# A change to a kernel

A Trainium2 kernel in Tile. Each change is traced through the code before it is run; then its result is given, and at the end why.

## The inputs

From the reference program:

~~~python
D_MODEL = 1024
BATCH = 1
SEQ = 1024
DEPTH = 2
N_MIXERS = 2
CONV_WIDTH = 31
POOL_WINDOWS = (2, 4, 8, 16)
N_POOL_GROUPS = len(POOL_WINDOWS)
POOL_GROUP_DIM = D_MODEL // N_POOL_GROUPS
D_FF = ((8 * D_MODEL // 3 + 255) // 256) * 256
N_ADA = 6
EPS = 1e-6
N_CONV_LAYERS = (DEPTH + 1) // 2
N_POOL_LAYERS = DEPTH // 2
kernel_name = "hybrid_conformer_conv_multiscale_pool_trunk"
_drawn_inputs = setup_inputs
def setup_inputs(seed: int = 0) -> dict:
    key = jax.random.key(seed)
    ks = iter(jax.random.split(key, 32))
    D, F = D_MODEL, D_FF
    nrm = lambda shape, s: jax.random.normal(next(ks), shape, jnp.float32) * s
    return {
        "x": nrm((BATCH, SEQ, D), 1.0),
        "c": nrm((BATCH, D), 1.0),
        "ada_w": nrm((DEPTH, D, N_ADA * D), 0.5 * D ** -0.5),
        "ada_b": nrm((DEPTH, N_ADA * D), 0.01),
        "norm_mix_g": 1.0 + nrm((DEPTH, D), 0.02),
        "norm_ffn_g": 1.0 + nrm((DEPTH, D), 0.02),
        "conv_w1": nrm((N_CONV_LAYERS, D, 2 * D), D ** -0.5),
        "conv_b1": nrm((N_CONV_LAYERS, 2 * D), 0.01),
        "conv_wdw": nrm((N_CONV_LAYERS, CONV_WIDTH, D), CONV_WIDTH ** -0.5),
        "conv_bdw": nrm((N_CONV_LAYERS, D), 0.01),
        "conv_ln_g": 1.0 + nrm((N_CONV_LAYERS, D), 0.02),
        "conv_ln_b": nrm((N_CONV_LAYERS, D), 0.01),
        "conv_w2": nrm((N_CONV_LAYERS, D, D), D ** -0.5),
        "conv_b2": nrm((N_CONV_LAYERS, D), 0.01),
        "pool_w": nrm((N_POOL_LAYERS, N_POOL_GROUPS, POOL_GROUP_DIM, POOL_GROUP_DIM), POOL_GROUP_DIM ** -0.5),
        "pool_ls": 1.0 + nrm((N_POOL_LAYERS, D), 0.02),
        "ffn_w_gate": nrm((DEPTH, D, F), D ** -0.5),
        "ffn_w_up": nrm((DEPTH, D, F), D ** -0.5),
        "ffn_w_down": nrm((DEPTH, F, D), F ** -0.5),
        "final_g": 1.0 + nrm((D,), 0.02),
    }
def setup_inputs(seed=0):
    import zlib
    import numpy as np
    out = dict(_drawn_inputs(seed))
    spreads = {}
    factors = {'ada_b': 2.817,
     'norm_mix_g': 3.078,
     'norm_ffn_g': 2.879,
     'conv_b1': 8.0,
     'conv_bdw': 5.308,
     'conv_ln_g': 3.871,
     'conv_ln_b': 8.0,
     'conv_b2': 5.964,
     'pool_ls': 4.758,
     'final_g': 2.836}
    for name, (base, spread) in spreads.items():
        noise = np.random.default_rng([zlib.crc32(name.encode()), seed]).standard_normal(out[name].shape)
        drawn = base * np.exp(spread * noise) if base else spread * noise
        out[name] = __import__('jax').numpy.asarray(drawn.astype(out[name].dtype))
    for name, factor in factors.items():
        out[name] = (out[name] * factor).astype(out[name].dtype)
    return out
~~~

## The kernel

This version passes the check below. Parts that the changes do not touch are left out, as marked.

~~~python
import math
from contextlib import ExitStack, contextmanager
import concourse.bass as bass
import concourse.tile as tile
from concourse import mybir
from concourse.masks import make_identity
from concourse._compat import with_exitstack
F32 = mybir.dt.float32
F32R = mybir.dt.float32r
I32 = mybir.dt.int32
AF = mybir.ActivationFunctionType
ALU = mybir.AluOpType
MUL, ADD, SUB = ALU.mult, ALU.add, ALU.subtract
P = 128
D = 1024
S = 1024
KT = D // P
F = 2816
NF = F // P
DEPTH = 2
CW = 31
HALO = CW - 1
WINDOWS = (2, 4, 8, 16)
PHALO = max(WINDOWS) - 1
ALIGN = 32
EPS = 1e-6
CHUNKS = ((0, 512), (512, 512))
CENTRED = (0, 2, 3, 1, 5, 6, 4, 7)
ENDS = ((0, 256), (256, 256))
GROUP = 2
W_BUFS = 9
RAW_BUFS = 4
ADA_BUFS = 2
BANKS = 6
FIRST = 4
SHARED = (5, 6)
PHASED = (7,)
PH = 4
SHIFTS = 8
# ... lines 40 to 51 stand in the diff
PREPARED = 120
PLAIN, UNTIL = 4, 18
WHOLE = 8
GATE_SLOTS = (6, 9, 12, 14, 17, 19, 22, 24)
T2_AT, T3_AT = ((0, 1), (0, 1), (1, 0), (0, 1)), ((1, 0), (1, 0), (0, 1), (1, 0))
TURNED = ((27,), (22, 25, 26, 29))
UP_SLOTS = (3, 6, 9, 11, 14, 17, 20, 23)
OUT_AT = 5
DELAY = {"stats": 2.75, "spread": 1.5}
DELAY_FIRST = {"stats": 2.75, "spread": 2.6}
DELAY_AMONG = {"stats": 2.75, "spread": 4.2}
DELAY_BEHIND = {"stats": 8, "spread": 4}
_COLS = {}
_n = 0
for _name, _w in (
    ("ada_b", DEPTH * 6 * KT), ("norm_mix_g", DEPTH * KT), ("norm_ffn_g", DEPTH * KT),
    ("conv_b1", 2 * KT), ("conv_bdw", KT), ("conv_ln_g", KT), ("conv_ln_b", KT), ("conv_b2", KT),
    ("c", KT), ("pool_ls", KT), ("final_g", KT), ("conv_wdw", CW * KT),
):
    _COLS[_name] = _n
    _n += _w
NVEC = _n
class Chunk:
    def __init__(self, i):
        self.i = i
        self.t0, self.n = CHUNKS[i]
        self.width = HALO + self.n
        self.made = 0
PRICES = {
    "V": {"": (0.07, 0.00104, 0.06)},
    "G": {"": (0.15, 0.0021, 0.06), "tensor_scalar": (0.2, 0.0009, 0.06), "memset": (0.06, 0.0, 0.0), "tensor_copy": (0.2, 0.0, 0.0)},
    "S": {"": (0.1, 0.00083, 0.09)},
}
class Engine:
    def __init__(self, eng, key, clock, prices, order):
        self.eng, self.key, self.clock, self.prices, self.order = eng, key, clock, prices, order
        self.spent = 0.0
    def price(self, name, n, scalars=0):
        fixed, each, scalar = self.prices.get(name, self.prices[""])
        return fixed + n * each + scalars * scalar
    def __getattr__(self, name):
        def issue(out, *args, **kw):
            n = math.prod(out.shape[1:])
            scalars = sum(1 for a in (*args, *kw.values()) if n > 1 and hasattr(a, "shape") and a.shape[-1] == 1)
            cost = self.price(name, n, scalars)
            self.clock[self.key] = max(self.clock[self.key], self.clock["PE"]) + cost
            self.spent += cost
            self.last = self.order(getattr(self.eng, name)(out, *args, **kw))
            return self.last
        return issue
@with_exitstack
def trunk(ctx, tc, xT, c, vec, ada, adan, w1, w2, wgu, wdn, wpl, wph, out):
    nc = tc.nc
    ctx.enter_context(tc.manual_schedule(engines={mybir.EngineType.PE}))
    clock = {"PE": 0.0, "V": 0.0, "G": 0.0, "S": 0.0}
    V_ = Engine(nc.vector, "V", clock, PRICES["V"], lambda i: order(i))
    G_ = Engine(nc.gpsimd, "G", clock, PRICES["G"], lambda i: order(i))
    S_ = Engine(nc.scalar, "S", clock, PRICES["S"], lambda i: order(i))
    engines = {"V": V_, "G": G_, "S": S_}
    last_mm, fixed = [None], [0.0025]
    synced = mybir.DependencyInfo(mybir.DependencyClass.Sync, mybir.DependencyReason.DATA)
    behind = [False]
    edge = mybir.DependencyInfo(mybir.DependencyClass.NoSync, mybir.DependencyReason.DATA)
    def matmul(out, lhsT, rhs, start, stop, **kw):
        n = out.shape[-1]
        clock["PE"] += n / 2400 * (1 if rhs.dtype == F32R else 4) + fixed[0]
        last_mm[0] = nc.tensor.matmul(out, lhsT, rhs, start=start, stop=stop, **kw).ins.name
    def order(ins):
        if behind[0] and last_mm[0] is not None:
            tc.add_manual_dep(ins.ins, last_mm[0], edge, reason="behind the products")
        return ins
    class Dma:
        def dma_start(self, *a):
            return order(nc.sync.dma_start(*a))
    sync = Dma()
    last_load = [None]
    def load_next(dst, src):
        d = nc.sync.dma_start(dst, src)
        if last_load[0] is not None:
            tc.add_manual_dep(d.ins, last_load[0], edge, reason="loads in order")
# ... lines 132 to 137 left out
    slots = ctx.enter_context(tc.tile_pool(name="slots", bufs=2 * KT))
    wts = ctx.enter_context(tc.tile_pool(name="wts", bufs=W_BUFS))
    raws = ctx.enter_context(tc.tile_pool(name="raws", bufs=RAW_BUFS))
    tmp = ctx.enter_context(tc.tile_pool(name="tmp", bufs=2))
    ps = ctx.enter_context(tc.tile_pool(name="ps", bufs=BANKS, space=bass.MemoryType.PSUM))
# ... lines 143 to 154 left out
        before = {k: engines[k].spent for k in "VG"}
# ... lines 156 to 181 left out
    class Task:
# ... lines 183 to 186 left out
        def step(self, e):
            if e != "V" or self.done or clock["PE"] < self.until and not forced[0]:
                return False
            try:
                if self.mark is None:
                    self.mark = clock["PE"] - V_.spent
                said = next(self.gen)
                if said == "wait":
                    return False
                if said in LOAD:
                    self.until = clock["PE"] + LOAD[said]
                    if said == "mean":
# ... lines 199 to 208 left out
    def slot(ch, name, dt=F32R):
        return slots.tile([P, ch.n], dt, tag=f"s{ch.i}", name=nm(name))
# ... lines 211 to 218 left out
    def bank(name):
        return ps.tile([P, 512], F32, tag="mm", name=nm(name))
    def spare_bank(name):
        return ps.tile([P, 512], F32, tag="ca", name=nm(name), bufs=2)
    alt = [0]
    def output(name, spread):
        if spread:
            alt[0] += 1
            if alt[0] % 4 == 0:
                return spare_bank(name)
        return bank(name)
# ... lines 230 to 236 left out
        return raws.tile([P, D], dt, tag="wide", name=nm(name), bufs=1)
# ... lines 238 to 242 left out
    crow = raws.tile([P, D], F32, tag="raw", name="crow")[0:1]
# ... lines 244 to 271 left out
        w = raws.tile([P, D], F32, tag="ada", name=nm("adaw"), bufs=ADA_BUFS)
        sync.dma_start(w, src)
        return w
    def ada_task(l, js):
        def gen():
            todo = [(j, k) for j in js for k in range(KT)]
            ws = [ada_load(ada[(l * 6 + j) * KT + k]) for j, k in todo[:ADA_BUFS]]
            for i, (j, k) in enumerate(todo):
                yield "next" if lax[0] else "slow"
# ... lines 281 to 302 left out
            eng.tensor_tensor(dst, dst, V(g, lk, n), op=MUL)
        elif j in (2, 5):
            dst = (gate_m if j == 2 else gate_f)[:, lk : lk + n]
            eng.tensor_scalar(dst, m, 1.0, None, op0=ADD)
            if j == 2 and l % 2 == 1:
                eng.tensor_tensor(dst, dst, V("pool_ls", k, n), op=MUL)
    Q = D // 4
    def ada_columns(js):
        todo = [(j, k) for j in js for k in range(KT)]
        src = lambda j, k: adan[k, :, (j - 2) * D : (j - 1) * D]
        ws = [ada_load(src(*t)) for t in todo[:ADA_BUFS]]
        rows, done = None, iter(())
        for i, (j, k) in enumerate(todo):
            if i % ADA_BUFS == 0:
                yield "late" if i == 0 else "second" if i == ADA_BUFS else "load"
                next(done, None)
                if k == 0:
                    acc = bank("ada")
                if rows is not None:
                    done, rows = columns_done(j - 1, rows, acc[:, Q : Q + KT]), None
                    next(done)
            w = ws.pop(0)
            for g in range(4):
                matmul(acc[32 * g : 32 * g + 32, :Q], ccols[:, k, :], w[:, g * Q : g * Q + Q], start=k == 0, stop=k == KT - 1)
            clock["PE"] -= 1.3
            if i % ADA_BUFS == ADA_BUFS - 1:
                ws += [ada_load(src(*t)) for t in todo[i + 1 : i + 1 + ADA_BUFS]]
            if k == KT - 1:
                rows = tmp.tile([P, Q], F32, tag="rows", name=nm("rows"), bufs=1)
                S_.copy(rows, acc[:, :Q])
                if hold[0] is not None:
                    tc.add_manual_dep(S_.last.ins, st["silu"], edge, reason="behind the gate")
        held_back.append((j, rows))
    held_back = []
    def columns_done(j, rows, cols):
        for h in range(2):
            matmul(cols[:, 4 * h : 4 * h + 4], rows[:, h * P : h * P + P], quarters, start=True, stop=True)
        yield
        m = mod[:, j * KT : (j + 1) * KT]
        V_.tensor_tensor(m.rearrange("p (q h) -> p q h", h=2), cols[:, :KT].rearrange("p (h q) -> p q h", h=2),
                         V("ada_b", j * KT, KT).rearrange("p (q h) -> p q h", h=2), op=ADD)
        ada_gains(0, j, 0, KT, G_)
        ada_done.add((0, j))
    def shift(l, j, k):
        b = (l * 6 + j) * KT + k
        return mod[:, b : b + 1]
    copies, hold = [], [None]
    scaled_taps = []
    def copied(ins):
        copies.append(ins)
        if hold[0] is not None:
            tc.add_manual_dep(ins, hold[0], edge, reason="behind the squares")
    def load_weight(src, n=D, load=nc.sync.dma_start, summed=False, low=None):
        raw = raws.tile([P, D], F32, tag="raw", name=nm("raw"))[:, :n]
        as_src = lambda t: t if len(src.shape) == 2 else t.rearrange("p (a b) -> p a b", a=src.shape[1])
        load(as_src(raw), src)
        hi, lo = (wts.tile([P, D], F32R, tag="w", name=nm("w"))[:, :n] for _ in range(2))
        S_.copy(hi, raw)
        copied(S_.last.ins)
        if summed:
            S_.activation(lo, raw, AF.Copy, scale=-1.0)
            copied(S_.last.ins)
            order(nc.gpsimd.dma_start(as_src(lo), src, accum_op=ADD))
            clock["G"] = max(clock["G"], clock["PE"]) + 1.0
            return hi, lo
        (low or either(n)).tensor_tensor(lo, raw, hi.bitcast(F32), op=SUB)
        return hi, lo
    def products(out, wt, k, act, first, last, o=0, n=None):
        wk = slice(k * P, (k + 1) * P)
        for i, (wp, a) in enumerate(((0, 0), (0, 1), (1, 0))):
            cols = act[a][:, o : o + n] if n else act[a]
            matmul(out, wt[wp][:, wk], cols, start=first and i == 0, stop=last and i == 2)
    def rsqrt(v, y, t):
        V_.tensor_scalar(y.bitcast(I32), v.bitcast(I32), 1, None, op0=ALU.logical_shift_right)
        V_.tensor_scalar(y.bitcast(I32), y.bitcast(I32), -1, 0x5F3759DF, op0=MUL, op1=ADD)
        yield
        for _ in range(3):
            V_.tensor_tensor(t, v, y, op=MUL)
            yield
            V_.scalar_tensor_tensor(t, t, -0.5, y, op0=MUL, op1=MUL)
            yield
            V_.scalar_tensor_tensor(y, t, 1.5, y, op0=ADD, op1=MUL)
            yield
    def warm(count):
        if count:
            idle = spare_bank("idle")
            for _ in range(count):
                matmul(idle[:, :P], ones, ones, start=True, stop=True)
    def mean_rsqrt(acc, n, keep=False, tag="col1", warmed=0, more=(), cover=(int, int, int)):
        count = n // P
        yield "stats"
        b = bank("var")
        parts = (acc, *more)
        cover[0]()
        for j, part in enumerate(parts):
            for i in range(count):
                matmul(b[:, i : i + 1], part[:, i * P : (i + 1) * P], ones[:, 0:1], start=not more or i + j == 0,
                       stop=part is parts[-1], **({"skip_group_check": True} if more else {}))
        warm(warmed)
        cover[1]()
        v, t = b[:, :count], b[:, 16 : 16 + count]
        V_.tensor_scalar(v, v, EPS, None, op0=ADD)
        col = tmp.tile([P, 16], F32, tag=tag, name=nm("col"), bufs=1)[:, :count]
        yield from rsqrt(v, col, t)
        yield "spread"
        r = spare_bank("rstd") if "taps_done" in st else bank("rstd")
        for i in range(count):
            matmul(r[:, i * P : (i + 1) * P], col[:, i : i + 1].broadcast_to([P, P]), ident, start=True, stop=True)
        warm(0 if more else warmed)
        cover[2]()
        r = r[:, :n]
        if not keep:
            return r
        held = temp(n, "ny", 2)
        S_.copy(held, r)
        return held
    class Squares:
        def __init__(self, ch, psum=False):
            self.ch, self.acc, self.psum = ch, None, psum
        def add(self, k):
            ch = self.ch
            if self.acc is None:
                self.acc = bank("acc") if self.psum else temp(ch.n, "acc", 2)
                S_.activation(self.acc, x[ch.i][k], AF.Square)
            else:
                sq = temp(ch.n)
                S_.activation(sq, x[ch.i][k], AF.Square)
                was = self.acc
                if self.psum and k == KT - 1:
                    self.acc = temp(ch.n, "acc", 2)
                V_.tensor_tensor(self.acc, was, sq, op=ADD)
    def sum_sq(srcs, n, into=None):
        acc = None
        for s in srcs:
            if acc is None:
                acc = temp(n, "acc", 2) if into is None else into[:, :n]
                S_.activation(acc, s, AF.Square)
            else:
                sq = temp(n)
                S_.activation(sq, s, AF.Square)
                V_.tensor_tensor(acc, acc, sq, op=ADD)
            yield
        return acc
    def xsub(ch, k, o, n):
        return x[ch.i][k][:, o : o + n]
    def rms(ch, keep=False):
        acc = yield from sum_sq(x[ch.i], ch.n)
        return (yield from mean_rsqrt(acc, ch.n, keep))
    def now(gen):
        while True:
            try:
                next(gen)
            except StopIteration as e:
                return e.value
    def modulated(ch, l, ffn, h, rstd, k, lows=None):
        lk = l * KT + k
        t = temp(ch.n)
        sc = (scale_f if ffn else scale_m)[:, lk : lk + 1]
        sh = shift(l, 3 if ffn else 0, k)
        V_.scalar_tensor_tensor(t, x[ch.i][k], sc, rstd, op0=MUL, op1=MUL)
        if lows and k > 1:
            tc.add_manual_dep(V_.last.ins, lows[k - 2], edge, reason="in the products' order")
        hi, lo = h[k]
        S_.activation(hi, t, AF.Identity, bias=sh)
        V_.scalar_tensor_tensor(lo, t, sh, hi.bitcast(F32), op0=ADD, op1=SUB)
        if lows is not None:
            lows.append(V_.last.ins.name)
    def norm(ch, l, ffn, key, keep=False, squares=None, **kw):
        h = [(slot(ch, "hhi"), slot(ch, "hlo")) for _ in range(KT)]
# ... lines 472 to 490 left out
    def run_units(cap, early):
# ... lines 492 to 495 left out
        def ahead():
            held = sum(cost(w) for w in loaded) + used[0] + reserve[0]
            while queue and (held + cost(queue[0]) <= cap or not loaded or isinstance(queue[0], Pair) and all(
# ... lines 499 to 503 left out
                else:
                    loaded.append(w.load() if isinstance(w, Pair) else load_weight(w, summed=True))
# ... lines 506 to 538 left out
    def conv_in(*todo, later=False):
        def emit(take):
            got = {}
            for each in todo:
# ... lines 543 to 551 left out
                b = [bank("a"), bank("g")]
# ... lines 553 to 565 left out
        tiles = list(dict.fromkeys(e[1] for e in todo if isinstance(e, tuple)))
        unit(emit, *[w1[p, i] for p in tiles for i in range(2)])
    def conv_split(ch, p, early):
        def emit(take):
            conv_u(ch, p)
            a, g = spare_bank("a"), spare_bank("g")
# ... lines 572 to 577 left out
            def part(ks):
                for k in ks:
                    products(g, wt, k, st["h", ch.i][k], k == 0, k == KT - 1)
            part(range(early))
            st["split"] = part
# ... lines 583 to 585 left out
    class Taps:
        def __init__(self, ch, p):
            self.ch, self.p, self.done, self.urgent = ch, p, False, False
            self.next, self.acc, self.part, self.busy = 0, None, None, 0
            tasks.append(self)
        def step(self, e):
# ... lines 592 to 597 left out
            if self.next < CW - 1:
                if e == "V" and self.acc is None and sum(isinstance(t, Taps) and t.acc is not None for t in tasks) >= 2:
                    return False
                if e == "G":
                    if self.acc is None and self.part is None and sum(isinstance(t, Taps) and t.part is not None for t in tasks) >= 2:
                        return False
                    if self.next >= CW - 3:
                        return False
                j = self.next
                self.next += 1
                if e == "V":
                    src = u[:, j : j + n]
                    if self.acc is None:
                        self.acc = spare_bank("ca")
# ... lines 612 to 619 left out
                elif self.part is None:
                    self.part = window(n, "pa")
                    G_.tensor_scalar(self.part, u[:, j : j + n], w(j), 0.0, op0=MUL, op1=ADD)
                    if st.get("behind norm"):
                        tc.add_manual_dep(G_.last.ins, st.pop("behind norm"), synced, reason="behind the norm")
                else:
# ... lines 626 to 628 left out
                    G_.tensor_tensor(self.part, self.part, pr, op=ADD)
# ... lines 630 to 632 left out
            if self.part is not None:
                V_.tensor_tensor(self.acc, self.part, self.acc, op=ADD)
# ... lines 635 to 641 left out
    class Phased:
        def __init__(self, i):
            self.i, self.p = i, PHASED[i]
        def load(self):
# ... lines 646 to 651 left out
        def forward(self):
            u = st["u", 0, self.p][:, : PH * PHLEN].rearrange("p (s q) -> p q s", q=PH)
            self.u = []
            for h in range(2):
                b = bank("ph")
# ... lines 657 to 664 left out
        def conv(self):
            b = bank("pc")
# ... lines 667 to 672 left out
        def back(self):
            b = bank("pz")
# ... lines 675 to 688 left out
    def centred(vs, mean, n):
        held = temp(n, "ny", 2)
        S_.copy(held, mean)
        for k in range(KT):
            if k % 3 == 1:
                G_.tensor_tensor(vs[k], vs[k], held, op=SUB)
            else:
                V_.tensor_tensor(vs[k], vs[k], mean, op=SUB)
# ... lines 697 to 726 left out
    def layer_norm_silu(ch):
# ... lines 728 to 735 left out
        yield "stats" if ch.i else "mean"
        b = bank("mean")
# ... lines 738 to 761 left out
    def conv_out(ch, squares, behind=None):
# ... lines 763 to 768 left out
        def emit_of(ds):
            def emit(take):
                del copies[:]
                wts = [take() for _ in ds]
                bs = [bank("y") for _ in ds]
# ... lines 774 to 813 left out
        bufs = [window(end, "win") for _ in range(2 if w > 2 else 1)]
# ... lines 815 to 849 left out
    def ffn_p1(ch, l, f, pick, soon=False, home=None, first=0):
        def emit(take):
# ... lines 852 to 859 left out
            with tc.high_priority(offset=first):
                gated(ch, f, outs, soon, home=home)
        return emit, (wgu[l, f, 0], wgu[l, f, 1])
    def gated(ch, f, outs, soon=False, held=None, home=None):
        if home is None:
            hi, lo = st["g", ch.i, f] = gslots(ch)
        elif home == "wide":
# ... lines 867 to 869 left out
            g = raws.tile([P, D], F32R, tag="ada", name=nm("gpair"), bufs=ADA_BUFS)
            st.setdefault("G", []).append(g)
            hi, lo = st["g", ch.i, f] = g[:, FRONT], g[:, BACK]
        t = temp(ch.n) if held is None and home is None else temp(ch.n, "ny", 2)
# ... lines 874 to 965 left out
    class Pair:
        def __init__(self, ch, l, f, which):
            self.ch, self.l, self.f, self.which, self.made = ch, l, f, which, None
        def load(self):
            self.raws, self.srcs = [], []
            for i in range(2):
                raw = raws.tile([P, D], F32, tag="raw", name=nm("raw"))
# ... lines 973 to 1017 left out
        S_.activation(lo, raw, AF.Copy, scale=-1.0)
# ... lines 1019 to 1025 left out
    class Downs:
# ... lines 1027 to 1032 left out
                self.raw = raws.tile([P, D], F32, tag="raw", name=nm("raw")).rearrange("p (f d) -> p f d", f=2)
                src = wdn[self.l, self.fs[0] : self.fs[0] + 2].rearrange("f p d -> p f d")[:, :, self.dps[0] * 2 * P : (self.dps[1] + 1) * 2 * P]
                nc.sync.dma_start(self.raw, src)
        def load(self, dp):
# ... lines 1037 to 1051 left out
        def slot(self, out=None):
            d = self.todo.pop(0)
            self.load(d // 2)
# ... lines 1055 to 1061 left out
            if d % 2 == 0:
                self.load(d // 2 + 1)
            pace()
    def ffn_pair(ch, l, me, following, downs, later, plain_first=False):
        def emit(take):
# ... lines 1067 to 1080 left out
            if downs is not None:
                downs.load(downs.dps[0])
            if later is not None:
                later.fetch()
            a, e = bank(name), bank(name)
# ... lines 1086 to 1116 left out
            if later is not None:
                later.load(later.dps[0])
# ... lines 1119 to 1140 left out
    def alone(downs, later=None):
        def emit(take):
            if later is not None:
                later.fetch()
            while downs.todo:
                downs.slot(lambda n: output(n, True))
                if later is not None and len(downs.todo) == 4:
                    later.load(later.dps[0])
            reserve[0] = 0
        return emit, ()
    def ffn_mixed(ch, l, plain, until, at_end=False, beside=None):
        soon = plain == 2
        before = []
# ... lines 1154 to 1159 left out
        for i, f in enumerate(range(plain - 2, until - 2, 2)):
            first, second = Downs(ch, l, (f, f + 1), (0, 1)), Downs(ch, l, (f, f + 1), (2, 3))
            for at, d in ((2 * i + 1, first), (2 * i + 2, second)):
# ... lines 1163 to 1175 left out
        paired.append((lambda take: last.load(last.dps[1]), ()))
# ... lines 1177 to 1220 left out
    class JointDowns(Downs):
# ... lines 1222 to 1224 left out
        def slot(self, out=None):
            d, ch = self.todo.pop(0)
            self.load(d // 2)
            wt = self.tiles[d // 2]
            b = (out or spare_bank)("dn")
# ... lines 1230 to 1234 left out
            if d % 2 == 0:
                self.load(d // 2 + 1)
# ... lines 1237 to 1286 left out
    def streamed(name, home):
        got = []
        for k in range(KT // 2):
            tiles = [slot(home, name) for _ in range(2)]
# ... lines 1291 to 1294 left out
    def joint_unit(l, me, following, downs, later, first=False, last=False):
        def emit(take):
# ... lines 1297 to 1305 left out
            a, left, right = bank(name), bank(name), bank(name)
# ... lines 1307 to 1311 left out
            def block(out, part, acts, start):
                for k, act in enumerate(acts):
                    cols = slice(k * P, (k + 1) * P)
                    for i, (wp, x_) in enumerate(((0, 0), (0, 1), (1, 0))):
                        matmul(out, w[part][wp][:, cols], act[x_], start=start and k + i == 0, stop=k == half - 1 and i == 2,
# ... lines 1317 to 1352 left out
            if later is not None:
                later.load(later.dps[0])
# ... lines 1355 to 1370 left out
            else:
# ... lines 1372 to 1379 left out
                for t, home, (ch, f) in zip((ra, qa, rb, qb), st["G"], ((A, 0), (A, 1), (B, 0), (B, 1))):
                    hi, lo = home[:, FRONT], home[:, BACK]
# ... lines 1382 to 1386 left out
    def ffn_joint(l, start):
# ... lines 1388 to 1394 left out
        def begin(take):
            mates[0].front()
            for each in mine[0]:
                for dp in each.dps:
                    each.load(dp)
# ... lines 1400 to 1404 left out
        (second,), (final,) = mine[-2:]
        return us, [alone(second, final), alone(final)]
    def ending(ch, l, fs):
# ... lines 1408 to 1431 left out
        def emit(take):
# ... lines 1433 to 1435 left out
            for s, (o, n) in enumerate(ENDS):
# ... lines 1437 to 1439 left out
                for d in range(KT):
                    if d % 2 == 0:
                        banks = {q: bank("dn") for q in (d, d + 1)}
# ... lines 1443 to 1455 left out
                    if d == 3 or d >= 6:
                        next(behind_it, None)
# ... lines 1458 to 1461 left out
                next(behind_it)
# ... lines 1463 to 1473 left out
    spread_c = [bank("c") for _ in range(2)]
# ... lines 1475 to 1507 left out
    warm(WARM[0])
    b = bank("var")
    count = A.n // P
    for i in range(count):
# ... lines 1512 to 1514 left out
    at = behind_that(summed, "while the tensor engine sums")
    gain_of(0)
    v, t = b[:, :count], b[:, 16 : 16 + count]
    V_.tensor_scalar(v, v, EPS, None, op0=ADD)
    at = behind_that(at, "in order")
    col = tmp.tile([P, 16], F32, tag="col1", name=nm("col"), bufs=1)[:, :count]
    now(rsqrt(v, col, t))
    rooted = V_.last.ins.name
    warm(WARM[1])
    r = bank("rstd")
    for i in range(count):
        matmul(r[:, i * P : (i + 1) * P], col[:, i : i + 1].broadcast_to([P, P]), ident, start=True, stop=True)
    warm(WARM[2])
    rstd_a = temp(A.n, "ny", 2)
    h_a = st["h", 0] = [(slot(A, "hhi"), slot(A, "hlo")) for _ in range(KT)]
    fb = [bank("first") for _ in range(BANKS)] + [spare_bank("first") for _ in range(2 * FIRST - BANKS)]
    for k in range(KT + 1):
# ... lines 1532 to 1535 left out
        if k > 0:
            dot = V_.last.ins.name
            if k > 1:
                V_.scalar_tensor_tensor(h_a[k - 1][1], t, mod[:, k - 1 : k], h_a[k - 1][0].bitcast(F32), op0=ADD, op1=SUB)
                if k < KT:
                    behind_that(dot, "the scalar engine's part takes that long")
# ... lines 1542 to 1544 left out
        if k < KT:
# ... lines 1546 to 1560 left out
            else:
                first_hi = S_.last.ins.name
                raw = raws.tile([P, D], F32, tag="raw", name=nm("raw"))
# ... lines 1564 to 1566 left out
                S_.copy(rstd_a, r)
                tc.add_manual_dep(S_.last.ins, first_hi, edge, reason="the first tile reads the bank")
                V_.tensor_tensor(wt[1], raw, wt[0].bitcast(F32), op=SUB)
                at = behind_that(t_last, "in order")
                V_.scalar_tensor_tensor(h_a[0][1], t, mod[:, 0:1], h_a[0][0].bitcast(F32), op0=ADD, op1=SUB)
                lo_last = behind_that(at, "in order")
    for e in clock:
        clock[e] = max(clock.values())
    fixed[0] = 0.0135
    early = []
    for i in range(2):
        early.append(load_weight(w1[FIRST, i], load=load_next))
        for k in range(EARLY_X + i, KT, 2):
            load_next(x[1][k], xT[:, k, B.t0 : B.t0 + B.n])
    acc_b = temp(B.n, "acc", 2)
    for k in range(KT):
        sq = window(B.n, "sq") if k else acc_b
        S_.activation(sq, x[1][k], AF.Square)
        if k:
            (G_ if k < EARLY_X else V_).tensor_tensor(acc_b, acc_b, sq, op=ADD)
    for p in range(FIRST):
        conv_u(A, p)
        conv_glu(A, p, fb[2 * p], fb[2 * p + 1])
    st["taps", 0], st["taps", 1] = [False] * KT, [False] * KT
    T = {}
    def put(name, gen, urgent=False, **kw):
        def emit(take):
            T[name] = Task(gen(), urgent, **kw)
        unit(emit)
    def need(*names):
        unit(lambda take: finish(*(T[n] for n in names)))
    def taps(ch, *ps):
        def emit(take):
            for p in ps:
                T["taps", ch.i, p] = Taps(ch, p)
        unit(emit)
    def ada_need(*names):
        def emit(take):
            while not all(n in ada_done for n in names):
                forced[0] = True
                t = T["ada", names[0][0]]
                e = "V"
                if not step(t, e):
                    raise RuntimeError("nothing moves")
            forced[0] = False
        unit(emit)
    def ada_first(take):
        T["ada", 0] = Task(ada_columns((2, 3, 4)), False, 0)
        T["ada", 0].free = True
    unit(ada_first)
    def norm_first():
        squares = Squares(B)
        squares.acc = acc_b
        yield "settle"
        yield from norm(B, 0, False, ("h", 1), squares=squares)
    unit(lambda take: T.__setitem__("norm_b", Task(norm_first(), True, delay=DELAY_FIRST)))
    taps(A, *range(FIRST))
    for p in range(FIRST, SHARED[0]):
        conv_in((A, p))
    ph = Phased(0)
    conv_in(*[(A, p) for p in SHARED], None, *[(B, p) for p in SHARED])
    conv_in((A, KT - 1), ph.load, (B, KT - 1), ph.forward)
    put("ln_a", lambda: layer_norm_silu(A), True)
    rest = list(range(SHARED[0]))
    for p in rest[:-1]:
        conv_in((B, p), later=p == rest[-2])
        if p < 2:
            unit(lambda take, piece=(ph.conv, ph.back)[p]: piece())
    unit(lambda take: finish(*(T["taps", 0, p] for p in range(KT) if p not in PHASED)))
    conv_split(B, rest[-1], EARLY_K)
    unit(lambda take: finish(T["ada", 0]))
    need("ln_a")
    unit(lambda take: [conv_glu(*each) for each in st.pop("glus")])
    sq_a = Squares(A)
    gates = ada_columns((5,))
    def spread_held(take):
        now(columns_done(*held_back.pop(), bank("adac")))
    gates_on = lambda *a: next(gates, None)
    conv_out(A, sq_a, {2: spread_held, 3: gates_on, 5: gates_on})
    def norm_split(take):
# ... lines 1647 to 1653 stand in the diff
    unit(lambda take: st.__setitem__("hi", S_.last.ins.name))
    unit(lambda take: (hold.__setitem__(0, None), stretch.__setitem__(0, STRETCH), fixed.__setitem__(0, 0.0025), reserve.__setitem__(0, 0)))
    unit(lambda take: conv_glu(*st.pop("behind"), st.pop("hi")))
    unit(lambda take: st.__setitem__("behind norm", V_.last.ins.name))
    taps(B, *range(KT))
    put("ln_b", lambda: layer_norm_silu(B))
    fa = ffn(A, 0, False)
    fa[:GROUP + 1] = [ffn_first(A, 0, gates_on), own(fa[GROUP])]
    for i, (e, ws) in enumerate(fa):
        if i == len(fa) - OUT_B:
            need("ln_b")
            sq_b = Squares(B)
            conv_out(B, sq_b)
            unit(lambda take: T.__setitem__("norm_bf", Task(norm(B, 0, True, ("h", 1), squares=sq_b), True)))
        if i == GROUP:
            unit(spread_held)
            unit(lambda take: T.__setitem__(("ada", 1), ada_task(1, range(6))))
        unit(e, *ws)
        if i == 0:
            unit(lambda take: (gates_on(), hold.__setitem__(0, st["silu"])))
        if i == 1:
            unit(lambda take: hold.__setitem__(0, None))
    need("norm_bf")
    unit(lambda take: stretch.__setitem__(0, 1.0))
    def pool_stats(ch, into=None):
        acc = yield from sum_sq(x[ch.i], ch.n, into)
        steps = st["spread", ch.i] = mean_rsqrt(acc, ch.n, True, "col2")
        for said in steps:
            if said == "spread":
                break
            yield said
    def pool(ch):
        st["mx"] = True
        yield from pool_h(ch, 1)
        for k in range(KT):
            yield from pool_mixed(ch, k)
    unit(lambda take: (lax.__setitem__(0, True), st.__setitem__("taps_done", True)))
    def add(us):
        for e, ws in us:
            unit(e, *ws)
    def pooled(us, ch, out_at):
        if ch.i == 0:
            ada_need((1, 0), (1, 1), (1, 2))
        put(("pool", ch.i), lambda: pool(ch))
        for i, (e, ws) in enumerate(us):
            if i == out_at:
                need(("pool", ch.i))
                squares = Squares(ch)
                for q in range(2):
                    pool_out(ch, 1, q, squares)
                if ch.i == 0:
                    ada_need((1, 3), (1, 4), (1, 5))
                put(("nf", ch.i), lambda: norm(ch, 1, True, ("hn", ch.i), True, squares), True, delay=DELAY_AMONG)
            unit(e, *ws)
        need(("nf", ch.i))
        unit(lambda take: st.__setitem__(("h", ch.i), st["hn", ch.i]))
    def put_eager(name, gen):
        def emit(take):
            T[name] = Task(gen(), False, 0)
            T[name].eager = True
            for _ in range(2):
                step(T[name], "V")
        unit(emit)
    def paired(ch, us):
        need(("T", ch.i))
        add(us)
    before, pairs, rest = ffn_mixed(B, 0, PLAIN, UNTIL)
    put(("T", 1), lambda: combined(B))
    add(before[:2])
    put(("stats", 0), lambda: pool_stats(A))
    add(before[2:])
    need(("stats", 0))
    paired(B, pairs)
    pooled(rest[:-1], A, OUT_AT)
    def stats_whole(ch):
        acc = yield from sum_sq(x[ch.i], ch.n)
        st["rstd", ch.i] = yield from mean_rsqrt(acc, ch.n, True, "col2")
    def given(key):
        return st.pop(key)
        yield
# ... lines 1734 to 1743 left out
    for f in range(0, WHOLE, 2):
        home = lambda f: "pair" if f + 2 >= WHOLE else "wide" if f + 3 == WHOLE else None
        p1 = lambda f: ffn_p1(A, 1, f, True, f > 3, home(f), LATER if f > 3 else 0)
# ... lines 1747 to 1769 left out
    before, pairs, rest = ffn_mixed(B, 1, 2, WHOLE, True, ("final_a", lambda: final(A)))
# ... lines 1771 to 1776 left out
def kernel(x, c, ada_w, ada_b, norm_mix_g, norm_ffn_g, conv_w1, conv_b1, conv_wdw, conv_bdw, conv_ln_g,
# ... lines 1778 to 1781 left out
    A = lambda a: np.ascontiguousarray(np.asarray(a))
# ... lines 1783 to 1823 left out
~~~

## The check

Each version is built for the chip and then run in the instruction-level simulator with its race detector on. The run must end, and the outputs must be finite and agree with the reference within bounds. A version can fail by a data race, a semaphore race, a deadlock, NaN or inf, wrong values, a read of memory that it has not written, or a refusal by the build. The simulator fills memory that was never written with NaN and refuses most reads of bytes that still belong to an earlier tile. Tile gives a tile its slot at its first write; tiles of one tag take their slots in the order in which the code first writes them, while other ready work may be reordered; a deadlock over slots is found when the kernel is built. The race detector takes semaphore waits and drains, with what follows from them, as order. Queue order serves between TensorE's matmuls and transposes, except in the row-tile case below; on another engine it does not order a compute instruction's write after an earlier compute instruction's read, whatever the distance. It also counts as data races, when nothing orders them, two engines on one PSUM bank and 32-partition quadrant, reads included; two matmuls from different row tiles of one tiling mode into one bank and quadrant; and two Pool instructions in which different Q7 cores both read or both write the same 16 partitions, the cores being counted from each operand's start partition. A wait on an engine's compute instruction covers its earlier compute instructions. Most reads of SBUF or PSUM bytes last written under another tensor's name are refused, padding included.

## Change 1, to the kernel above

~~~diff
--- before.py
+++ after.py
@@ -40,12 +40,12 @@
 PHTAPS = 29
 PHLEN = 135
 OUT_B = 3
-LOAD = {"load": 9.0, "late": 5.0, "second": 11.0, "settle": 8.0, "mean": 8.5, "slow": 18.0, "next": 4.0}
+LOAD = {"load": 9.0, "late": 5.0, "second": 11.0, "settle": 8.0, "mean": 11.0, "slow": 18.0, "next": 4.0}
 AHEAD = 4
 STRETCH = 1.35
 LATER = 300
 WARM = (22, 10, 6)
-COVER, EARLY_K, COVER_K = 4, 2, (5, 8)
+COVER, EARLY_K, COVER_K = (2, 2, 4), 3, (5, 8)
 FREE = 4
 EARLY_X = 4
 WARM_LAST = 5
@@ -1647,7 +1647,7 @@
         part = st.pop("split")
         ends = EARLY_K, *COVER_K, KT
         pieces = [range(ends[i], ends[i + 1]) for i in range(3)]
-        cover = (lambda: (gates_on(), part(pieces[0])), lambda: part(pieces[1]), lambda: (part(pieces[2]), warm(COVER)))
+        cover = (lambda: (gates_on(), part(pieces[0]), warm(COVER[0])), lambda: (part(pieces[1]), warm(COVER[1])), lambda: (part(pieces[2]), warm(COVER[2])))
         T["norm_a"] = Task(norm(A, 0, True, ("h", 0), squares=sq_a, cover=cover), True)
     unit(norm_split)
     need("norm_a")
~~~

### Trace

1. The diff, in order.
- `LOAD["mean"]` goes from 8.5 to 11.0. It feeds `self.until` in `Task.step`, with no buffer or semaphore of its own.
- `EARLY_K` goes from 2 to 3. It moves a boundary in `ends` and the argument of `conv_split(B, rest[-1], EARLY_K)`.
- `COVER` becomes `(2, 2, 4)`.
- In `norm_split`, the first two lambdas gain `warm(COVER[0])` and `warm(COVER[1])`, and the third takes `warm(COVER[2])`. Each call takes a PSUM tile of tag "ca", `bufs=2`.

2. `LOAD["mean"]`: `self.until = clock["PE"] + LOAD[said]`, and `step` returns False until the modelled clock arrives or `forced[0]` is set. `finish` is not printed in full, but `need("ln_a")` still ends the task. The number only moves emission; Tile derives the semaphores from whatever is emitted. No fault is visible here.

3. `EARLY_K`: `ends` was (2, 5, 8, 8) and is (3, 5, 8, 8). `part(range(early))` now covers k = 0, 1, 2. The pieces are range(3, 5) = 3, 4; range(5, 8) = 5, 6, 7; range(8, 8) = empty. Does any k repeat or go missing? Every k from 0 to 7 occurs once, `start` falls at k = 0 with the first product, and `stop` at k = 7 with the third. The extra early k reads `st["h", 1][2]`, as the other B products do. The group for `g` is intact.

4. `COVER` as a tuple: is a tuple ever passed to `range`? The printed uses index it: `warm(COVER[0])` gives 2, then 2, then 4. Each `idle[:, :P]` is [128,128] fp32, written with `start=True, stop=True` and `ones` as both operands, so shape and engine are legal. No printed line passes the whole tuple.

5. Which slot does `idle` get? `spare_bank` is `ps.tile([P, 512], F32, tag="ca", ..., bufs=2)`. `BANKS` = 6 tiles of "mm" plus 2 of "ca" make the 8 PSUM banks the Trainium skill gives, so "ca" has no third slot. `conv_split` has `a, g = spare_bank("a"), spare_bank("g")`: both slots, once written. The earlier A taps are finished before `conv_split`.

6. When are `a` and `g` given back? `g` is written in parts: k = 0..2 in the split, 3..4 in cover[0], 5..7 in cover[1]. The visible consumer is `conv_glu(*st.pop("behind"), st.pop("hi"))`, a unit after `need("norm_a")`. Lines 572-577 and 583-585 are left out, so the contents of "behind" are not printed; the call form matches `conv_glu(A, p, fb[2 * p], fb[2 * p + 1])` plus an ordering argument. On that reading both tiles live until that unit.

7. The order before the change. In `mean_rsqrt`: variance matmuls follow `cover[0]()`, then `cover[1]()`, then the `rstd` matmuls, then `cover[2]()`. The only `idle` came in cover[2], behind all of `g` and behind the `rstd` matmuls. It could wait for `conv_glu`: that needs `g` complete and `hi` done, both resting on TensorE work ahead of `idle`. The chain ends.

8. The order after it. cover[0] issues k = 3, 4 of `g`, then 2 matmuls into a new "ca" tile. TensorE's order is manual (`manual_schedule(engines={mybir.EngineType.PE})`), so nothing after can pass. The first `idle` matmul waits for `a` or `g` to be released. `g` still lacks k = 5, 6, 7, which stand in cover[1] behind `idle`. Could `a` alone go free? A gated product takes `a` together with the gate from `g`, so its read is in the same late `conv_glu`. That unit also waits for `hi`, which needs `rstd`, made from variance matmuls that stand behind cover[0]. The first idle write waits on work queued behind itself.

9. The remaining calls: cover[1]'s `idle` follows all of `g` but precedes the `rstd` matmuls on which `hi` rests, so it closes a second cycle through `st["hi"]`. cover[2] keeps the old position.

10. Data hazards: `idle` never shares a bank with a live tile, since Tile withholds the slot. No PSUM collision or unwritten read arises.

11. Weighing: the cycle over the two "ca" slots comes first and holds on every schedule if `a` and `g` both stay until `conv_glu`. The one doubt is the hidden lines, which could evacuate `a` early. The forecast is a deadlock over slots, found when the kernel is built.

Verdict before the run: it deadlocks (chance of passing: 23 in 100).

### Result

The version deadlocked.

~~~text
DeadlockException: Deadlock detected!
Tile adaw_522_2798 (needed by I-2799, InstDMACopy from kernel.py::125) is waiting for a slot of tag 'ada' of pool 'raws' (bufs=2); all of that tag's slots are held by adaw_491_2633, adaw_492_2635.
Tile idle_493_2643 (needed by I-2644, InstMatmult from kernel.py::118) is waiting for a slot of tag 'ca' of pool 'ps' (bufs=2); all of that tag's slots are held by a_388_2180, g_389_2181.
Tile raw_551_2945 (needed by I-2946, InstDMACopy from kernel.py::358) is waiting for a slot of tag 'raw' of pool 'raws' (bufs=4); all of that tag's slots are held by raw_506_2717, raw_539_2914, raw_542_2920, raw_546_2936.
Tile w_508_2720 (needed by I-2722, InstActivation from kernel.py::99) is waiting for a slot of tag 'w' of pool 'wts' (bufs=9); all of that tag's slots are held by w_377_2093, w_378_2094, w_457_2514, w_458_2515, w_466_2565, w_467_2566, w_472_2603, w_473_2604, w_507_2719.
If the tiles on a line above must be live at the same time, raise bufs= for their tag or give some of them another tag.
  line 1819, in kernel: with tile.TileContext(nc, schedule_with_timeline_sim=True) as tc:
~~~

## Trying a fix

Steps 5 to 9 found this fault: `idle_493_2643` is refused a slot of tag 'ca' (bufs=2) held by `a_388_2180` and `g_389_2181`, whose `conv_glu` waits for products and sums queued behind `idle`. The first two `warm` calls must draw from another tag; "mm" has `BANKS` = 6.

~~~diff
--- before.py
+++ after.py
@@ -384,7 +384,7 @@
             V_.scalar_tensor_tensor(y, t, 1.5, y, op0=ADD, op1=MUL)
             yield
-    def warm(count):
+    def warm(count, take=spare_bank):
         if count:
-            idle = spare_bank("idle")
+            idle = take("idle")
             for _ in range(count):
                 matmul(idle[:, :P], ones, ones, start=True, stop=True)
@@ -1648,5 +1648,5 @@
         ends = EARLY_K, *COVER_K, KT
         pieces = [range(ends[i], ends[i + 1]) for i in range(3)]
-        cover = (lambda: (gates_on(), part(pieces[0]), warm(COVER[0])), lambda: (part(pieces[1]), warm(COVER[1])), lambda: (part(pieces[2]), warm(COVER[2])))
+        cover = (lambda: (gates_on(), part(pieces[0]), warm(COVER[0], bank)), lambda: (part(pieces[1]), warm(COVER[1], bank)), lambda: (part(pieces[2]), warm(COVER[2])))
         T["norm_a"] = Task(norm(A, 0, True, ("h", 0), squares=sq_a, cover=cover), True)
     unit(norm_split)
~~~

The early `idle` tiles no longer need `a` or `g`. Of the six "mm" banks, the gate columns keep "ada", and "var", two `idle` tiles and "rstd" make at most five; the earlier "y" banks drain without later TensorE work. `COVER[2]` keeps its old tag and place, behind everything `conv_glu` needs. The remaining risk is a hidden "mm" holder or a fault in the shifted `EARLY_K` that the deadlock hid; both look unlikely. Chance of passing: 88 in 100.

The patched version passed the check.

The run confirms that tag "mm" serves the first two `idle` tiles; the patched version was not run on a chip. The patch cures the fault and keeps the change's values and the places of its three `warm` calls; it rewrites the `cover` line so that the first two calls pass `bank`, at the price of up to two "mm" slots for a while. "Must draw from another tag" is too strong: moving the calls would also do. `conv_glu` as the last reader, and the "y" banks' draining, are guesses at left-out lines.

## Why change 1 failed

The rule is the slot rule stated in the check plus the code's manual TensorE order: in that order, a TensorE first write of a tile that waits for a slot must not stand ahead of a TensorE instruction without which no slot of its tag comes free. In the first passing kernel the only `warm(COVER)` stood in cover[2], behind all of `g` and the `rstd` matmuls.

On a chip. The build stops while the instructions are being ordered, so no program exists and nothing reaches a chip.

The trace in hindsight. Step 8 decided it, with step 5's count of two "ca" slots. Step 6 rested on left-out lines for what "behind" holds, and steps 8 and 9 for how `conv_glu` uses `hi`. The message settles the doubt of step 11: `a` was not released early, since both tiles are named as holders together. The cycle that step 9 sees in cover[1] was not reached in the failing run. In the patched version the first two calls use `bank`, which avoids both cycles, and the third stays on "ca", where step 9 leaves it.

To carry over. When a matmul that first writes a PSUM tile is added to a manually ordered TensorE stream or moved in it, count the live tiles of its tag at that point. If they fill the tag's slots, check that at least one slot can come free without a TensorE instruction that stands behind that matmul.
